# A change to a kernel

A Trainium2 kernel in raw Bass. Each change is traced through the code before it is run; then its result is given, and at the end why.

## The inputs

From the reference program:

~~~python
D_MODEL = 1024
BATCH = 1
SEQ = 1024
DEPTH = 1
CONV_CH = D_MODEL // 2
CONV_WIDTH = 31
DA_HEADS = 4
DA_HEAD_DIM = 64
DA_V_DIM = 2 * DA_HEAD_DIM
ATTN_W = DA_HEADS * DA_V_DIM
N_BRANCH = 2
COL_CONV = 2 * CONV_CH
COL_Q = DA_HEADS * 2 * DA_HEAD_DIM
COL_K = DA_HEADS * 2 * DA_HEAD_DIM
COL_V = ATTN_W
COL_GATE = N_BRANCH * D_MODEL
IN_COLS = COL_CONV + COL_Q + COL_K + COL_V + COL_GATE
N_GROUPS = 4
EXPERTS_PER_GROUP = 8
N_EXPERTS = N_GROUPS * EXPERTS_PER_GROUP
TOP_K_IN_GROUP = 2
D_EXPERT = D_MODEL // 2
Q_BLOCK = 128
ROW_BLOCK = 128
EPS = 1e-6
HEAD_DIM = 64
RWKV_HEADS = 4
RWKV_N = 64
RWKV_W = RWKV_HEADS * RWKV_N
RWKV_DECAY_RANK = 64
RWKV_AAA_RANK = 64
RWKV_GATE_RANK = 128
RWKV_LN_EPS = 64e-5
MLSTM_HEADS = 4
MLSTM_DV = 64
MLSTM_DK = 32
MLSTM_W = MLSTM_HEADS * MLSTM_DV
MLSTM_CONV = 4
MLSTM_CHUNK = 64
GATE_SOFTCAP = 15.0
SWA_Q_HEADS = 4
SWA_KV_HEADS = 2
SWA_WINDOW = 128
SWA_W = SWA_Q_HEADS * HEAD_DIM
SWA_KV_W = SWA_KV_HEADS * HEAD_DIM
FOX_HEADS = 4
def setup_inputs(seed=0):
    out = dict(first_inputs(seed))
    for name, value in second_inputs(seed + 1).items():
        if name != "x":
            out[name + "_2"] = value
    return out
def setup_inputs(seed=0):
    import zlib
    import numpy as np
    out = dict(_drawn_inputs(seed))
    spreads = {}
    factors = {'lambda_q1': 3.038,
     'b_router_group': 3.118,
     'b_router_expert': 3.335,
     'rwkv_w_up_2': 4.029,
     'rwkv_ln_b_2': 6.377,
     'mlstm_conv_b_2': 4.361,
     'mlstm_b_i_2': 8.0,
     'swa_sinks_2': 42.885,
     'ffn_conv_b_2': 5.223}
    for name, (base, spread) in spreads.items():
        noise = np.random.default_rng([zlib.crc32(name.encode()), seed]).standard_normal(out[name].shape)
        drawn = base * np.exp(spread * noise) if base else spread * noise
        out[name] = jnp.asarray(drawn.astype(out[name].dtype))
    for name, factor in factors.items():
        out[name] = (out[name] * factor).astype(out[name].dtype)
    return out
~~~

## The kernel

This version passes the check below. Parts that the changes do not touch are left out, as marked.

~~~python
import math
from contextlib import ExitStack
import numpy as np
import concourse.bass as bass
from concourse import mybir
F32 = mybir.dt.float32
F32R = mybir.dt.float32r
I32 = mybir.dt.int32
U32 = mybir.dt.uint32
ACT = mybir.ActivationFunctionType
ALU = mybir.AluOpType
AX = mybir.AxisListType.X
P = 128
S = 1024
D = 1024
NT = S // P
KT = D // P
HALF = 512
EPS = 1e-6
# ... lines 20 to 35 left out
DFF = 2816
FFT = DFF // P
# ... lines 38 to 96 left out
    def __init__(self, nc, A, out, ctx):
        self.nc, self.A, self.out, self.ctx = nc, A, out, ctx
        self.ps = ctx.enter_context(nc.psum_tensor("banks", [P, 8, HALF], F32))
        self.sems = []
        self.tables = {}
# ... lines 102 to 110 left out
    def sem(self, name):
        self.sems.append(self.nc.alloc_semaphore(name))
        return self.sems[-1]
# ... lines 114 to 117 left out
    def sb(self, scope, name, shape, dt=F32, side=None):
        return scope.enter_context(self.nc.sbuf_tensor(name, shape, dt, side=side))
    @staticmethod
    def fetch_rows(sp, first, weight, *landed):
        for b in range(2):
            sp.dma_start(first[:, b, :], weight[0][b * P:(b + 1) * P, 0:HALF]).then_inc(landed[b % len(landed)], 16)
    def dram(self, name, shape, dt=F32):
        return self.nc.dram_tensor(name, shape, dt).ap()
# ... lines 126 to 129 left out
        tile, row, _ = self.vplaces[name]
# ... lines 131 to 134 left out
    nc, A = K.nc, K.A
    tiles = vector_places()[1]
    x_landed = [K.sem(f"x_landed{h}") for h in range(2)]
    zeroed, landed, const_landed = K.sem("rows_zeroed"), K.sem("rows_landed"), K.sem("const_landed")
    turned, lam_landed, lam_dot, lam_exp = K.sem("rows_turned"), K.sem("lam_landed"), K.sem("lam_dot"), K.sem("lam_exp")
    squared, meaned, rooted = K.sem("n1_squared"), K.sem("n1_meaned"), K.sem("n1_rooted")
    loads = 0
    with ExitStack() as scope, nc.Block() as block:
        rows = K.sb(scope, "vector_rows", [P, tiles, P])
# ... lines 144 to 147 left out
        junk = K.sb(scope, "n1_junk", [P, D])
        ss = K.row_squares
# ... lines 150 to 170 left out
        def _(pe):
            pe.wait_ge(const_landed, 16)
            pe.wait_ge(landed, 16 * len(sources))
            for t in range(tiles):
                mm = nc.tensor.transpose(K.ps[:, 0, t * P:(t + 1) * P], rows[:, t, :], K.const("ident"))
            mm.then_inc(turned, 1)
# ... lines 177 to 213 left out
def norm_and_turn(K, tag, x, gain, hi, lo, room, landed=None, keep=None):
    nc = K.nc
    squared, meaned, rooted, rated, begun = (K.sem(f"{tag}_{n}") for n in ("squared", "meaned", "rooted", "rated", "begun"))
    scaled, turned, gained, rounded = (K.sem(f"{tag}_{n}") for n in ("scaled", "turned", "gained", "rounded"))
    with ExitStack() as scope, nc.Block() as block:
        junk = None if landed is None else K.sb(scope, f"{tag}_junk", [P, D])
        ss = K.row_squares
        rstd = K.sb(scope, f"{tag}_rstd", [P, NT])
        xn = K.sb(scope, f"{tag}_xn", [P, 2, D])
# ... lines 223 to 226 left out
            def _(sp):
                sp.dma_start(keep.rearrange("(t p) d -> p t d", p=P), x[:]).then_inc(x_kept, 16)
                sp.wait_ge(x_kept, 16)
# ... lines 230 to 259 left out
            def times_gain(t, b):
                dve.wait_ge(turned, t + 3)
                nc.vector.tensor_tensor(whole[:, b], K.ps[:, 2 * b:2 * b + 2, :].rearrange("p c (k n) -> p (c k) n", n=P),
                                        gain.unsqueeze(2).to_broadcast([P, KT, P]), ALU.mult).then_inc(gained, 1)
            def rest(t, b):
                tokens = bass.ds(t * P, P)
                dve.wait_ge(rounded, t + 1)
                nc.vector.tensor_tensor(lo[:, :, tokens], whole[:, b], hi[:, :, tokens].bitcast(F32), ALU.subtract)
                dve.drain()
# ... lines 269 to 294 left out
    def __init__(self, K, tag, x, rstd, gain, hi, lo, whole, xn):
        self.K, self.x, self.rstd, self.gain, self.hi, self.lo, self.xn = K, x, rstd, gain, hi, lo, xn
        self.whole = whole.rearrange("p b (k n) -> p b k n", k=KT)
        self.scaled, self.turned, self.gained, self.rounded, self.parted = (K.sem(f"{tag}_{n}") for n in
            ("scaled", "turned", "gained", "rounded", "parted"))
# ... lines 300 to 315 left out
    def times_gain(self, dve, t):
        b = t % 2
        dve.wait_ge(self.turned, t + 1)
        self.K.nc.vector.tensor_tensor(self.whole[:, b], self.K.ps[:, 4 + 2 * b:6 + 2 * b, :].rearrange("p c (k n) -> p (c k) n", n=P),
                                       self.gain.unsqueeze(2).to_broadcast([P, KT, P]), ALU.mult).then_inc(self.gained, 1)
    def rest(self, dve, t):
        tokens = slice(t * P, (t + 1) * P)
        dve.wait_ge(self.rounded, t + 1)
        self.K.nc.vector.tensor_tensor(self.lo[:, :, tokens], self.whole[:, t % 2], self.hi[:, :, tokens].bitcast(F32),
                                       ALU.subtract).then_inc(self.parted, 1)
        dve.drain()
# ... lines 327 to 343 left out
    def first_units(self, pe, split, banks, w_hi, w_lo, projected, halves=True):
        mm = self.K.nc.tensor.matmul
# ... lines 346 to 370 left out
        self.y, self.junk, self.weights, self.dest, self.results, self.keep = y, junk, weights, dest, results, keep
        self.SLOTS = y.shape[1]
        self.gathered = [K.sem(f"{tag}_gathered{t}") for t in range(NT)]
        self.added, self.squared, self.meaned, self.rooted, self.rated = (K.sem(f"{tag}_{n}") for n in
            ("added", "squared", "meaned", "rooted", "rated"))
        self.x_kept = K.sem(f"{tag}_x_kept")
# ... lines 377 to 388 left out
    def square(self, act, q):
        for t in (2 * q, 2 * q + 1):
            act.wait_ge(self.added, t + 1)
            self.K.nc.scalar.activation(self.junk, self.x[:, t, :], ACT.Square, accum_out=self.rstd[:, t:t + 1])
            act.drain()
        act.sem_inc(self.squared, 1)
    def root(self, act, q):
        pair = self.rstd[:, 2 * q:2 * q + 2]
        act.wait_ge(self.meaned, q + 1)
        self.K.nc.scalar.activation(pair, pair, ACT.Sqrt).then_inc(self.rooted, 1)
# ... lines 399 to 459 left out
def project_columns(K, tag, weight, h_hi, h_lo, units, slabs, norm, w, gates=None, stores=None, beside=None):
# ... lines 461 to 465 left out
    landed = [K.sem(f"{tag}_landed{b}") for b in range(2)]
    rounded, split, projected, chunked, kept, gates_kept = (K.sem(f"{tag}_{n}") for n in
        ("rounded", "split", "projected", "chunked", "kept", "gates_kept"))
    SLOTS = 4
    stored = [K.sem(f"{tag}_stored{b}") for b in range(SLOTS)] if stores else []
    with ExitStack() as scope, nc.Block() as block:
        w_hi = K.sb(scope, f"{tag}_w_hi", [P, 2, KT * P], F32R)
        w_lo = K.sb(scope, f"{tag}_w_lo", [P, 2, KT * P], F32R)
# ... lines 474 to 625 left out
    A_UNITS, SLABS, B_UNITS, SLOTS = 2 * CT, 3, 2 * KT, 4
# ... lines 627 to 635 left out
    landed = [K.sem(f"p_landed{b}") for b in range(2)]
    stored = [K.sem(f"p_stored{b}") for b in range(SLOTS)]
    rounded, split, projected, chunked, kept, gated, convolved = (K.sem(f"p_{n}") for n in
        ("rounded", "split", "projected", "chunked", "kept", "gated", "convolved"))
# ... lines 640 to 655 left out
        w_hi = K.sb(scope, "p_w_hi", [P, 2, KT * P], F32R)
        w_lo = K.sb(scope, "p_w_lo", [P, 2, KT * P], F32R)
        stage = K.sb(scope, "p_stage", [P, SLOTS, HALF])
        c_rstd = K.sb(scope, "cn_rstd", [P, S])
        ss = K.sb(scope, "qk_ss", [P, NT, GROUPS_QK])
        rstd = K.sb(scope, "qk_rstd", [P, NT, GROUPS_QK])
# ... lines 662 to 809 left out
        def _(pool):
            for n in range(CHUNKS_BEFORE + B_UNITS):
                pool.wait_ge(rounded, n + 1)
                nc.gpsimd.tensor_tensor(w_lo[:, n % 2, 0:size(n)], w[:, n % 2, 0:size(n)], w_hi[:, n % 2, 0:size(n)].bitcast(F32),
                                        ALU.subtract).then_inc(split, 1)
# ... lines 815 to 833 left out
            def times_gain(t):
                dve.wait_ge(q_turned, t + 1)
                tt(x[:, :, t * P:(t + 1) * P], K.ps[:, 4 + 2 * (t % 2):6 + 2 * (t % 2), :].rearrange("p c (k n) -> p (c k) n", n=P),
                   K.qk_gain[:].unsqueeze(2).to_broadcast([P, 2 * HEADS, P]), ALU.mult).then_inc(q_kept, 1)
# ... lines 838 to 877 left out
def group_norm_and_turn(K, tag, src, groups, gain, dst, gate=None):
# ... lines 879 to 881 left out
    squared, summed, meaned, rooted, scaled, turned, kept = (K.sem(f"{tag}_{n}") for n in
        ("squared", "summed", "meaned", "rooted", "scaled", "turned", "kept"))
    with ExitStack() as scope, nc.Block() as block:
        sq = K.sb(scope, f"{tag}_sq", [P, 2, width])
        ss = K.sb(scope, f"{tag}_ss", [P, NT, groups])
        rstd = K.sb(scope, f"{tag}_rstd", [P, NT, groups])
        xn = K.sb(scope, f"{tag}_xn", [P, 2, width])
# ... lines 889 to 947 left out
def soft_attention(K, tag, q_tiles, k_tiles, values, v_col, dv, o, paired, exps_room, turned_room, decay=None):
    nc = K.nc
    pairs = q_tiles.shape[1]
# ... lines 951 to 969 left out
        low = K.sb(scope, f"{tag}_low", [P, 2, NT])
# ... lines 971 to 1152 left out
            def fill(dst, value):
                ones = K.const("ones")[0:HD, 0:1].to_broadcast([HD, S])
                for n in range(4):
                    nc.vector.tensor_scalar(dst[other(n % 2), n, :], ones, value, None, ALU.mult)
# ... lines 1157 to 1182 left out
    nc, A = K.nc, K.A
# ... lines 1184 to 1188 left out
    landed = [K.sem(f"m_landed{b}") for b in range(2)]
# ... lines 1190 to 1192 left out
     o_split) = (K.sem(f"m_{n}") for n in ("rounded", "split", "projected", "gated", "conv_rounded", "conv_split", "squared", "summed",
                                           "meaned", "rooted", "scaled", "turned", "gained", "o_rounded", "o_split"))
    with ExitStack() as scope, nc.Block() as block:
        w_hi = K.sb(scope, "m_w_hi", [P, 2, CT * P], F32R)
        w_lo = K.sb(scope, "m_w_lo", [P, 2, CT * P], F32R)
# ... lines 1198 to 1201 left out
        ss = K.sb(scope, "m_ss", [P, NT, HEADS])
        rstd = K.sb(scope, "m_rstd", [P, NT, HEADS])
# ... lines 1204 to 1249 left out
            def fill(n):
                act.wait_ge(landed[n % 2], 16 * (n // 2) + 16)
                nc.scalar.activation(w_hi[:, n % 2, :], w[:, n % 2, :], ACT.Copy).then_inc(rounded, 1)
# ... lines 1253 to 1271 left out
        def _(pool):
            for n in range(2 * C):
                pool.wait_ge(rounded, n + 1)
                nc.gpsimd.tensor_tensor(w_lo[:, n % 2, :], w[:, n % 2, :], w_hi[:, n % 2, :].bitcast(F32), ALU.subtract).then_inc(split, 1)
# ... lines 1276 to 1299 left out
            def rest(t):
                dve.wait_ge(o_rounded, t + 1)
                tt(o_lo[:, :, t * P:(t + 1) * P], whole[:, t % 2].rearrange("p (k n) -> p k n", n=P), o_hi[:, :, t * P:(t + 1) * P].bitcast(F32), ALU.subtract).then_inc(o_split, 1)
# ... lines 1303 to 1329 left out
    nc, A = K.nc, K.A
    NL = GROUPS + EXPERTS
    landed, slab_landed = [K.sem(f"wo_landed{b}") for b in range(2)], [K.sem(f"wo_slab_landed{b}") for b in range(2)]
    x_landed, rounded, split, slab_rounded, slab_split, chunked, projected = (K.sem(f"wo_{n}") for n in
        ("x_landed", "rounded", "split", "slab_rounded", "slab_split", "chunked", "projected"))
    added, squared, meaned, rooted, scaled, turned, kept, routed, biased = (K.sem(f"r_{n}") for n in
        ("added", "squared", "meaned", "rooted", "scaled", "turned", "kept", "routed", "biased"))
    r_landed = K.sem("r_landed")
    stored = [K.sem(f"r_stored{b}") for b in range(2)]
    with ExitStack() as scope, nc.Block() as block:
        w, v = K.sb(scope, "wo_w", [P, 2, HALF]), K.sb(scope, "wo_v", [P, 2, HALF])
        def raw(k):
            return first[:, k, :] if k < 2 else w[:, k % 2, :]
        w_hi, w_lo = (K.sb(scope, f"wo_w_{part}", [P, 2, HALF], F32R) for part in ("hi", "lo"))
# ... lines 1344 to 1472 left out
            def add(t):
                dve.wait_ge(projected, NT + t)
                tt(x[:, t, HALF:D], x[:, t, HALF:D], K.ps[:, t % 2, :], ALU.add).then_inc(added, 1)
# ... lines 1476 to 1503 left out
    def __init__(self, K, scope):
        self.K = K
        self.ring = K.sb(scope, "e_ring", [P, self.SLOTS, D])
        self.landed = [K.sem(f"e_landed{s}") for s in range(self.SLOTS)]
        self.x = K.sb(scope, "e_x", [P, 2, D])
        self.gathered = [K.sem(f"e_gathered{b}") for b in range(2)]
# ... lines 1510 to 1528 left out
        def _(dve):
            nc.vector.memset(nothing[:], 0.0).then_inc(zeroed, 1)
        @block.sync
        def _(sp):
            sp.wait_ge(zeroed, 1)
            width = nothing.shape[1]
            sp.dma_start(results[sure * P:ROWS].rearrange("(p b) (c d) -> p (b c) d", p=P, d=width),
                         nothing[:].unsqueeze(1).to_broadcast([P, (BLOCKS - sure) * D // width, width])).then_inc(cleared, 16)
# ... lines 1537 to 1667 left out
        def _(pool):
            pool.wait_ge(indexed, 1)
            for b in range(2):
                pool.indirect_dma_start(experts.x[:, b, :], None, expert_rows, bass.IndirectOffsetOnAxis(ap=index[:, b:b + 1], axis=0)) \
                    .then_inc(experts.gathered[b], 16)
# ... lines 1673 to 1703 left out
def run_experts(K, rows, index, expert_of_block, pairs, results, experts, cleared, z_first):
    nc, A = K.nc, K.A
    SLOTS, PARTS, LEAD = ExpertWeights.SLOTS, 8, 4
# ... lines 1707 to 1713 left out
    with ExitStack() as scope, nc.Block() as block:
# ... lines 1715 to 1751 left out
            def load(name, block, i, b, j):
                n, slot, _ = stream(i, b, j)
                e = experts.expert(sp, expert_of_block, block)
                experts.load(sp, name, e, range(slot, slot + 4), n + 1, w_split)
# ... lines 1756 to 1841 left out
        def _(act):
# ... lines 1843 to 1847 left out
            def round_step(i, b, j):
                n, slot, part = stream(i, b, j)
# ... lines 1850 to 1902 left out
            for b in range(2):
                act.wait_ge(stored[b], used * 16 + 16)
                act.sem_inc(ended, 1)
        @block.vector
        def _(dve):
            tt = nc.vector.tensor_tensor
            def split_w(n, slot, part):
                dve.wait_ge(w_rounded, n + 1)
                tt(w_lo[:, part, :], experts.ring[:, slot, :], w_hi[:, part, :].bitcast(F32), ALU.subtract).then_inc(w_split, 1)
            def split_x(n, b):
                dve.wait_ge(x_rounded, n + 1)
                tt(xT_lo[:, b], x_banks, xT_hi[:, b].bitcast(F32), ALU.subtract).then_inc(x_kept, 1)
# ... lines 1915 to 1919 left out
            def split_mid(blocks):
                dve.wait_ge(mid_rounded, blocks)
                tt(midT_lo[:].rearrange("p k n -> p (k n)"), mid_bank, midT_hi[:].rearrange("p k n -> p (k n)").bitcast(F32),
                   ALU.subtract).then_inc(mid_kept, 1)
# ... lines 1924 to 1933 left out
            dve.sem_inc(w_split, SLOTS + LEAD)
# ... lines 1935 to 1941 left out
            with dve.Fori(0, BLOCKS // 2) as i:
                with dve.If(i < used):
                    step(i, 0)
                with dve.If(i + 1 < used):
                    step(i, 1)
            for j in range(4):
                if j == 1:
                    gate_up(used * 2, tail(used, 0)[0])
# ... lines 1950 to 2013 stand in the diff
            for t in range(NT):
                sp.wait_ge(added, t + 1)
                sp.dma_start(out[t * P:(t + 1) * P, :], x[:, t, :]).then_inc(stored, 16)
            if not squares:
                sp.wait_ge(stored, 16 * NT)
        @block.tensor
        def _(pe):
            mm = nc.tensor.matmul
            def product(t, b, first, last):
                bank, tokens = K.ps[:, t, :], slice(t * P, (t + 1) * P)
                mm(bank, s_hi[:, b, tokens], w_hi[:, b, :], start=first, stop=False)
                mm(bank, s_hi[:, b, tokens], w_lo[:, b, :], start=False, stop=False)
                return mm(bank, s_lo[:, b, tokens], w_hi[:, b, :], start=False, stop=last)
            def chunk(q, b, s, first=False, last=False):
                pe.wait_ge(split, q * 4 + (2 * b + 6))
                for t in range(NT):
                    if first and s:
                        pe.wait_ge(kept, t + 1)
                    done = product(t, b, first, last)
                    if t == NT - 1:
                        done.then_inc(chunked, 1)
                    elif last:
                        done.then_inc(projected, 1)
            pe.sem_inc(chunked, 2)
# ... lines 2038 to 2046 left out
            with pe.Fori(pairs + 1, LAST - 1) as q:
                for b in range(2):
                    chunk(q, b, 1)
            pe.wait_ge(split, LAST * 4 + 8)
            for t in range(NT):
                for b in range(4):
                    done = product(t, b, False, b == 3)
                done.then_inc(projected, 1)
        @block.scalar
# ... lines 2056 to 2065 stand in the diff
            def row_square(t):
                act.wait_ge(added, t + 1)
                if t:
# ... lines 2069 to 2082 stand in the diff
                if t == NT - 1:
                    act.wait_ge(chunked, depth + 2)
                else:
                    act.wait_ge(projected, t + 1)
                half_square(0, t)
            fill(pairs, 1, 1)
            with act.Fori(1, pairs - 1) as i:
# ... lines 2090 to 2096 stand in the diff
                act.wait_ge(projected, NT + t)
                half_square(1, t)
                act.wait_ge(meaned, t + 1)
                nc.scalar.activation(rstd[:, t:t + 1], rstd[:, t:t + 1], ACT.Sqrt).then_inc(rooted, 1)
                if squares and t:
                    row_square(t - 1)
            if squares:
                row_square(NT - 1)
                act.wait_ge(row_squared, NT)
        @block.vector
        def _(dve):
            tt = nc.vector.tensor_tensor
            def rest(q, b, slot, raw, c):
# ... lines 2110 to 2123 stand in the diff
            rest(pairs, 0, 0, w[:, 0, :], 0)
            dve.wait_ge(gain_landed, 16)
            for t in range(NT):
                times_gain(0, t)
            rest(pairs, 1, 1, w[:, 1, :], 1)
            with dve.Fori(1, pairs - 1) as i:
                for b in range(2):
                    rest(i + pairs, b, b, w[:, b, :], i * 2 + b)
            for b in range(2):
                rest(LAST, b, 2 + b, w[:, b, :], depth - 2 + b)
            nc.vector.tensor_scalar(ss[:, 0, :], ss[:, 0, :], 1.0 / D, EPS, ALU.mult, ALU.add)
            dve.wait_ge(x_landed, 16)
            dve.drain()
            for t in range(NT):
                times_gain(1, t)
                nc.vector.scalar_tensor_tensor(rstd[:, t:t + 1], ss[:, 1, t:t + 1], 1.0 / D, ss[:, 0, t:t + 1], ALU.mult, ALU.add) \
                    .then_inc(meaned, 1)
                dve.wait_ge(rooted, t + 1)
                nc.vector.reciprocal(rstd[:, t:t + 1], rstd[:, t:t + 1])
                dve.drain()
# ... lines 2144 to 2149 stand in the diff
    KH, NH, RING = KT // 2, NT // 2, 5
    LAST = FFT - 1
    order = [(0, 1), (0, 2), (1, 1), (1, 2), (0, 5), (0, 6), (0, 7), (0, 3), (1, 5), (0, 4), (1, 6), (1, 3), (1, 7)] \
        + [step for j in range(2, FFT) for step in ((j, 1), (j - 1, 4), (j, 5), (j, 6), (j, 2), (j, 3), (j, 7))] + [(LAST, 4)]
    at = {step: n for n, step in enumerate(order)}
    landed = [K.sem(f"u_landed{b}") for b in range(2)]
    scaled, turned, gained, own_rounded, own_parted, lowered, chained, crossed, sum_rounded, sum_parted = (K.sem(f"u_{n}") for n in
        ("scaled", "turned", "gained", "own_rounded", "own_parted", "lowered", "chained", "crossed", "sum_rounded", "sum_parted"))
    meaned, rooted, rated = (K.sem(f"u_{n}") for n in ("meaned", "rooted", "rated"))
    summed, rounded, split, made, copied, x_taken, b_taken, c_taken, d_taken, kept, filtered, gelued, done, stored, fetched = (
        K.sem(f"u_{n}") for n in ("summed", "rounded", "split", "made", "copied", "x_taken", "b_taken", "c_taken", "d_taken",
                                  "kept", "filtered", "gelued", "done", "stored", "fetched"))
    ss = K.row_squares
    gain = K.vec("norm_ffn_pre_2", 0, KT)
    with ExitStack() as scope, nc.Block() as block:
        own_hi, own_lo = (K.sb(scope, f"u_own_{part}", [P, 3, KH, HALF], F32R) for part in ("hi", "lo"))
        w = K.sb(scope, "u_w", [P, 2, 2, KT, P])
        w_hi, w_lo = (K.sb(scope, f"u_w_{part}", [P, RING, KH, P], F32R) for part in ("hi", "lo"))
# ... lines 2168 to 2173 left out
        w_sums = [w_sum[:], flat[:, 5 * S:7 * S].rearrange("p (m k n) -> p m k n", m=4, k=KH)]
# ... lines 2175 to 2181 left out
        def bank(j, m):
            return K.ps[:, 4 * (j % 2) + BANK[m], :]
        def left(j, m):
# ... lines 2185 to 2197 left out
        def _(sp):
            def load(j):
                for up_half in range(2):
                    cols = columns(j)
                    sp.dma_start(w[:, j % 2, up_half], w_up[:, :, up_half * DFF + cols.start:up_half * DFF + cols.stop]).then_inc(landed[j % 2], 16)
            def store(j):
                sp.wait_ge(done, j + 1)
                sp.dma_start(rows[columns(j), :], c).then_inc(stored, 16)
            def fetch(b):
                sp.wait_ge(b_taken, FFT - 1 + b)
                sp.dma_start(first[:, b, :], A["ffn_w_down_2"][0][b * P:(b + 1) * P, 0:HALF]).then_inc(fetched, 16)
# ... lines 2209 to 2223 left out
        def _(pe):
# ... lines 2225 to 2233 left out
            def right(part, m, k, q):
# ... lines 2235 to 2240 left out
            def product(j, m, q=None):
# ... lines 2242 to 2257 left out
                out, opens = bank(j, m), m in (1, 7, 5, 6)
# ... lines 2259 to 2285 left out
        def _(pool):
            tt = nc.gpsimd.tensor_tensor
            def lower(u):
                low = slice(0, KH)
# ... lines 2290 to 2292 left out
            def chain(u):
                t, low, high = NH + u, slice(0, KH), slice(KH, KT)
# ... lines 2295 to 2320 left out
        def _(act):
            def fill(n):
# ... lines 2323 to 2336 left out
            def round_own(t):
                act.wait_ge(gained, t + 1)
                if t < NH:
                    out, src = own_hi[:, 0:2, :, t * P:(t + 1) * P], tile_of(t).rearrange("p (h k) n -> p h k n", h=2)
# ... lines 2341 to 2396 left out
            def fill(n):
                if n >= len(order):
                    return
                dve.wait_ge(rounded, n + 1)
                tt(w_lo[:, n % RING], left(*order[n]), w_hi[:, n % RING].bitcast(F32), ALU.subtract).then_inc(split, 1)
            def times_gain(t):
                b = t % 2
                dve.wait_ge(turned, t + 1)
                tt(tile_of(t), K.ps[:, 4 + 2 * b:6 + 2 * b, :].rearrange("p c (k n) -> p (c k) n", n=P),
                   gain.unsqueeze(2).to_broadcast([P, KT, P]), ALU.mult).then_inc(gained, 1)
# ... lines 2407 to 2502 left out
class MixerGates:
# ... lines 2504 to 2513 left out
    def on_sync_first(self, sp):
        Z, R, A = self.Z, self.R, self.K.A
# ... lines 2516 to 2536 left out
    def on_vector(self, dve, m):
# ... lines 2538 to 2540 left out
        CAP, DK = 15.0, 32
# ... lines 2542 to 3142 left out
def rwkv_chunks(K, zm, W, scratch, y, band_rows, out):
    nc = K.nc
    H, N = 4, 64
# ... lines 3146 to 3314 left out
            def root(t):
                act.wait_ge(varied, t + 1)
                nc.scalar.activation(var[:, t % 2], var[:, t % 2], ACT.Sqrt).then_inc(rooted, 1)
# ... lines 3318 to 3423 left out
def first_block(K, x, weights, dest, z_scope):
# ... lines 3425 to 3427 left out
    with ExitStack() as outer:
        nothing, cleared = K.sb(outer, "nothing", [P, 256]), K.sem("e_cleared")
        with ExitStack() as right:
            with ExitStack() as inner:
# ... lines 3432 to 3445 left out
                first = x[:, NT - 1, :].rearrange("p (b n) -> p b n", b=2)
# ... lines 3447 to 3459 left out
def mixers(K, x, combining, h_hi, h_lo, z_first, h_scope, y_scope):
    nc = K.nc
    both = ("hi", "lo")
    R = {name: K.dram(name, (RW, S)) for name in ("fox_q", "fox_k", "swa_q", "swa_k", "mlstm_o")}
# ... lines 3464 to 3470 left out
    with ExitStack() as scope:
        sb = lambda name, shape: K.sb(scope, name, shape)
        gates = sb("z_gates", [P, 3, S])
        Z = {"mlstm": sb("z_mlstm", [P, 2, 3 + S]), "gates": gates[0:4]}
        K.tables["rwkv_consts"] = sb("rwkv_table", [P, K.A["rwkv_consts"].shape[1]])
        with ExitStack() as inner:
            z, zm = K.sb(inner, "z_rwkv", [P, 8, 1 + S]), x
            Z["rwkv"] = z
            W = {"kk": K.sb(inner, "rwkv_kk", [P, 2, S]), "whole": K.sb(inner, "rwkv_whole", [P, 2, S // CHUNK])}
# ... lines 3480 to 3488 left out
            yT = K.sb(y_scope, "yT", [P, KT, S], side="right")
# ... lines 3490 to 3500 left out
        values = Z["values"]
# ... lines 3502 to 3520 left out
def build(nc, A, out):
    with ExitStack() as ctx:
        K = Kernel(nc, A, out, ctx)
        K.place_vectors()
        x_kept, x_mixed = K.dram("x_kept", (S, D)), K.dram("x_mixed", (S, D))
        h_scope, y_scope = ctx.enter_context(ExitStack()), ctx.enter_context(ExitStack())
        with ExitStack() as scope:
# ... lines 3528 to 3532 left out
            h_hi, h_lo = (K.sb(h_scope, f"h2_{part}", [P, KT, S], F32R, side="right") for part in ("hi", "lo"))
            yT = mixers(K, x, (weights, dest, results, x_kept), h_hi, h_lo, z_first, h_scope, y_scope)
        with ExitStack() as scope:
            xn, first = K.sb(scope, "u_xn", [P, 2, S]), K.sb(scope, "u_first", [P, 2, HALF])
            f_rows = K.dram("ffn_rows", (DFF, S))
            with ExitStack() as inner:
# ... lines 3539 to 3552 stand in the diff
        "norm_mix_pre_2", "norm_mix_post_2", "norm_ffn_pre_2", "norm_ffn_post_2", "rwkv_mu_2", "rwkv_w0_2", "rwkv_w_up_2",
        "rwkv_a0_2", "rwkv_a_up_2", "rwkv_g_up_2", "rwkv_k_k_2", "rwkv_k_a_2", "rwkv_r_k_2", "rwkv_ln_w_2", "rwkv_ln_b_2",
        "mlstm_conv_w_2", "mlstm_conv_b_2", "mlstm_b_i_2", "mlstm_b_f_2", "mlstm_norm_2", "swa_sinks_2", "fox_b_f_2", "rel_bias_2",
        "ffn_w_up_2", "ffn_conv_w_2", "ffn_conv_b_2", "ffn_w_down_2"]
def kernel(**inputs):
# ... lines 3558 to 3563 left out
    for name, a in given.items():
        arrays[f"in_{name}_dram"] = a
        A[name] = nc.dram_tensor(f"in_{name}_dram", a.shape, mybir.dt.from_np(a.dtype), kind="ExternalInput").ap()
# ... lines 3567 to 3570 left out
~~~

## The check

Each version is built for the chip and then run in the instruction-level simulator with its race detector on. The run must end, and the outputs must be finite and agree with the reference within bounds. A version can fail by a data race, a semaphore race, a deadlock, NaN or inf, wrong values, a read of memory that it has not written, or a refusal by the build. The simulator fills memory that was never written with NaN and refuses most reads of bytes that still belong to an earlier tile.

## Change 1, to the kernel above

~~~diff
--- before.py
+++ after.py
@@ -1950,64 +1950,42 @@
                 if j == 2:
                     split_mid(used * 2)
                 split_w(*tail(used, j))
-def project_and_add(K, tag, srcT, depth, weight, gain_row, x, y, src, out, squares=False, first=None, rows=None, head=None):
+def project_and_add(K, tag, srcT, depth, weight, gain_row, x, y, src, out, squares=False, aside=None):
     nc = K.nc
     landed = [K.sem(f"{tag}_landed{b}") for b in range(2)]
     gain_landed, x_landed, stored = K.sem(f"{tag}_gain_landed"), K.sem(f"{tag}_x_landed"), K.sem(f"{tag}_stored")
     rounded, split, chunked, projected, squared, kept, meaned, rooted, added, row_squared = (K.sem(f"{tag}_{n}") for n in
         ("rounded", "split", "chunked", "projected", "squared", "kept", "meaned", "rooted", "added", "row_squared"))
     pairs = depth // 2
-    row_landed = [K.sem(f"{tag}_row_landed{b}") for b in range(2)] if rows is not None else None
-    own = 16 if first is None else 0
     ahead = min(NT // 2 + 2, pairs - 1)
     LAST = 2 * pairs - 1
     with ExitStack() as scope, nc.Block() as block:
         w = K.sb(scope, f"{tag}_w", [P, 2, HALF])
-        opening = w if first is None else first
         w_hi, w_lo = (K.sb(scope, f"{tag}_w_{part}", [P, 4, HALF], F32R) for part in ("hi", "lo"))
         s_hi, s_lo = (K.sb(scope, f"{tag}_s_{part}", [P, 4, S], F32R) for part in ("hi", "lo"))
         gain = K.sb(scope, f"{tag}_gain", [P, D])
         junk = K.sb(scope, f"{tag}_junk", [P, D])
         ss = K.sb(scope, f"{tag}_ss", [P, 2, NT])
         rstd = K.sb(scope, f"{tag}_rstd", [P, NT])
-        def source(c):
-            return head[:, c, :] if head is not None and isinstance(c, int) and c < 2 else srcT[:, c, :]
+        if aside is not None:
+            @block.gpsimd
+            def _(pool):
+                aside.on_gpsimd(pool)
         @block.sync
         def _(sp):
             def load(q, b, s, c):
                 row = sp.snap(c * P)
                 sp.wait_ge(split, q * 4 + (2 * b + 1))
                 sp.dma_start(w[:, b, :], weight[0][bass.ds(row, P), s * HALF:(s + 1) * HALF]).then_inc(landed[b], 16)
-            def load_rows(i):
+            K.fetch_rows(sp, w, weight, *landed)
+            with sp.Fori(1, pairs) as i:
                 for b in range(2):
-                    c = 2 * i + b
-                    if i >= 2:
-                        sp.wait_ge(row_landed[b], 16 * (i - 1))
-                    sp.dma_start(srcT[:, c, :], rows[c * P:(c + 1) * P, :]).then_inc(row_landed[b], 16)
-            if first is None:
-                K.fetch_rows(sp, w, weight, *landed)
-            if rows is None:
-                with sp.Fori(1, pairs) as i:
-                    for b in range(2):
-                        load(i, b, 0, i * 2 + b)
-            else:
-                for i in range(1, pairs):
-                    for b in range(2):
-                        sp.wait_ge(split, 4 * i + 2 * b + 1)
-                        sp.dma_start(w[:, b, :], weight[0][(2 * i + b) * P:(2 * i + b + 1) * P, 0:HALF]).then_inc(landed[b], 16)
-                    if i == 1:
-                        load_rows(1)
-                    if i + 1 < pairs:
-                        load_rows(i + 1)
+                    load(i, b, 0, i * 2 + b)
             sp.dma_start(gain[:], gain_row.to_broadcast([P, D])).then_inc(gain_landed, 16)
-            if first is None:
-                sp.dma_start(x[:], src.rearrange("(t p) d -> p t d", p=P)).then_inc(x_landed, 16)
+            sp.dma_start(x[:], src.rearrange("(t p) d -> p t d", p=P)).then_inc(x_landed, 16)
             with sp.Fori(0, ahead) as i:
                 for b in range(2):
                     load(i + pairs, b, 1, i * 2 + b)
-            if first is not None:
-                sp.wait_ge(split, (pairs + NT // 2 - 1) * 4 + 8)
-                sp.dma_start(x[:], src.rearrange("(t p) d -> p t d", p=P)).then_inc(x_landed, 16)
             with sp.Fori(ahead, pairs) as i:
                 for b in range(2):
                     load(i + pairs, b, 1, i * 2 + b)
@@ -2056,10 +2034,10 @@
         def _(act):
             copy = lambda out, a: nc.scalar.activation(out, a, ACT.Copy).then_inc(rounded, 1)
             def fill(q, b, c):
-                act.wait_ge(landed[b], q * 16 + own)
+                act.wait_ge(landed[b], q * 16 + 16)
                 act.wait_ge(chunked, q * 2 + (b + 1))
                 copy(w_hi[:, b, :], w[:, b, :])
-                copy(s_hi[:, b, :], source(c))
+                copy(s_hi[:, b, :], srcT[:, c, :])
             def half_square(s, t):
                 act.drain()
                 nc.scalar.activation(junk[:, 0:HALF], K.ps[:, t, :], ACT.Square, accum_out=ss[:, s, t:t + 1]).then_inc(squared, 1)
@@ -2069,14 +2047,11 @@
                     act.wait_ge(row_squared, t)
                 nc.scalar.activation(junk[:], x[:, t, :], ACT.Square, accum_out=K.row_squares[:, t:t + 1]).then_inc(row_squared, 1)
             for b in range(2):
-                if first is None:
-                    act.wait_ge(landed[b], 16)
-                copy(w_hi[:, b, :], opening[:, b, :])
-                copy(s_hi[:, b, :], source(b))
+                act.wait_ge(landed[b], 16)
+                copy(w_hi[:, b, :], w[:, b, :])
+                copy(s_hi[:, b, :], srcT[:, b, :])
             with act.Fori(1, pairs) as i:
                 for b in range(2):
-                    if rows is not None:
-                        act.wait_ge(row_landed[b], i * 16)
                     fill(i, b, i * 2 + b)
             fill(pairs, 0, 0)
             for t in range(NT):
@@ -2090,7 +2065,7 @@
                 for b in range(2):
                     fill(i + pairs, b, i * 2 + b)
             for b in range(2):
-                act.wait_ge(landed[b], LAST * 16 + own)
+                act.wait_ge(landed[b], LAST * 16 + 16)
                 copy(w_hi[:, 2 + b, :], w[:, b, :])
                 copy(s_hi[:, 2 + b, :], srcT[:, depth - 2 + b, :])
             for t in range(NT):
@@ -2110,14 +2085,14 @@
                 dve.wait_ge(rounded, q * 4 + (2 * b + 1))
                 tt(w_lo[:, slot, :], raw, w_hi[:, slot, :].bitcast(F32), ALU.subtract).then_inc(split, 1)
                 dve.wait_ge(rounded, q * 4 + (2 * b + 2))
-                tt(s_lo[:, slot, :], source(c), s_hi[:, slot, :].bitcast(F32), ALU.subtract).then_inc(split, 1)
+                tt(s_lo[:, slot, :], srcT[:, c, :], s_hi[:, slot, :].bitcast(F32), ALU.subtract).then_inc(split, 1)
             def times_gain(s, t):
                 cols = slice(s * HALF, (s + 1) * HALF)
                 dve.wait_ge(squared, s * NT + t + 1)
                 tt(y[:, t, cols], K.ps[:, t, :], gain[:, cols], ALU.mult).then_inc(kept, 1)
             dve.sem_inc(split, 4)
             for b in range(2):
-                rest(0, b, b, opening[:, b, :], b)
+                rest(0, b, b, w[:, b, :], b)
             with dve.Fori(1, pairs) as i:
                 for b in range(2):
                     rest(i, b, b, w[:, b, :], i * 2 + b)
@@ -2144,6 +2119,260 @@
                 nc.vector.scalar_tensor_tensor(x[:, t, :], y[:, t, :], rstd[:, t:t + 1], x[:, t, :], ALU.mult, ALU.add) \
                     .then_inc(added, 1)
     return stored
+class DownSums:
+    def __init__(self, K, scope, sums):
+        self.K, self.sums = K, sums
+        self.landed, self.stored = [K.sem(f"t_landed{b}") for b in range(2)], K.sem("t_stored")
+        self.raw, self.out = K.sb(scope, "t_raw", [P, 2, 2, D]), K.sb(scope, "t_out", [P, 4, HALF])
+    def on_gpsimd(self, pool):
+        K, tt, out = self.K, self.K.nc.gpsimd.tensor_tensor, self.out
+        weight = K.A["ffn_w_down_2"][0].rearrange("(h k p) n -> p h k n", h=2, p=P)
+        target = self.sums.rearrange("m (k p) n -> p k m n", p=P)
+        def load(k):
+            pool.dma_start(self.raw[:, k % 2], weight[:, :, k, :]).then_inc(self.landed[k % 2], 16)
+        load(0)
+        for k in range(FFT // 2):
+            if k + 1 < FFT // 2:
+                load(k + 1)
+            pool.wait_ge(self.landed[k % 2], 16 * (k // 2 + 1))
+            (b11, b12), (b21, b22) = ([self.raw[:, k % 2, h, c * HALF:(c + 1) * HALF] for c in range(2)] for h in range(2))
+            if k:
+                pool.wait_ge(self.stored, 16 * k)
+            tt(out[:, 0], b12, b11, ALU.subtract)
+            tt(out[:, 2], b22, b12, ALU.subtract)
+            pool.drain()
+            tt(out[:, 1], b22, out[:, 0], ALU.subtract)
+            pool.drain()
+            tt(out[:, 3], b21, out[:, 1], ALU.subtract)
+            pool.drain()
+            pool.dma_start(target[:, k], out[:]).then_inc(self.stored, 16)
+        pool.wait_ge(self.stored, 16 * (FFT // 2))
+def ffn_down(K, f, head, rows, first, sums, y, src, out):
+    nc, A = K.nc, K.A
+    weight, gain_row = A["ffn_w_down_2"][0], A["norm_ffn_post_2"]
+    DEPTH, SLOTS, H = FFT // 2, 4, NT // 2
+    PRODUCTS = (1, 2, 5, 6, 7, 3, 4)
+    steps = [(i, k) for i in range(7) for k in range(DEPTH)]
+    LAST = len(steps) - 1
+    landed, row_landed = ([K.sem(f"fd_{n}{b}") for b in range(SLOTS)] for n in ("landed", "row_landed"))
+    x_landed = [K.sem(f"fd_x_landed{h}") for h in range(2)]
+    gain_landed, stored = K.sem("fd_gain_landed"), K.sem("fd_stored")
+    formed, rounded, split, chunked, ended, copied, c11_kept, u_made, v_made, c22_made, c12_made, c21_made, gained, squared, meaned, rooted, added = (
+        K.sem(f"fd_{n}") for n in ("formed", "rounded", "split", "chunked", "ended", "copied", "c11_kept", "u_made", "v_made", "c22_made",
+                                   "c12_made", "c21_made", "gained", "squared", "meaned", "rooted", "added"))
+    with ExitStack() as scope, nc.Block() as block:
+        w = K.sb(scope, "fd_w", [P, SLOTS, HALF])
+        w_hi, w_lo, s_hi, s_lo = (K.sb(scope, f"fd_{n}", [P, SLOTS, HALF], F32R) for n in ("w_hi", "w_lo", "s_hi", "s_lo"))
+        gain = K.sb(scope, "fd_gain", [P, D])
+        junk = K.sb(scope, "fd_junk", [P, HALF])
+        ss = K.sb(scope, "fd_ss", [P, 2, NT])
+        rstd = K.sb(scope, "fd_rstd", [P, NT])
+        left, right = slice(0, HALF), slice(HALF, D)
+        def block_of(depth, tokens, k):
+            c = depth * DEPTH + k
+            return (head if c < 2 else f)[:, c, tokens * HALF:(tokens + 1) * HALF]
+        def operand(i, k):
+            depth, tokens = {1: (0, 0), 2: (1, 0), 5: (0, 1), 6: (0, 0), 7: (0, 1), 3: (1, 0), 4: (1, 1)}[PRODUCTS[i]]
+            return block_of(depth, tokens, k)
+        def raw(n):
+            return first[:, n, :] if n < 2 else w[:, n % SLOTS, :]
+        def weight_rows(i, k):
+            m = PRODUCTS[i]
+            low, high = slice(k * P, (k + 1) * P), slice((DEPTH + k) * P, (DEPTH + k + 1) * P)
+            return {1: weight[low, left], 2: weight[high, left], 3: weight[high, right]}[m] if m <= 3 else sums[{5: 0, 6: 1, 7: 2, 4: 3}[m], low, :]
+        def bank(i, t):
+            return K.ps[:, (H if PRODUCTS[i] in (5, 3) else 0) + t, :]
+        def x_tile(t):
+            at = 2 + 2 * (t % H)
+            return f[:, at:at + 2, right if t < H else left]
+        def wait_end(eng, i, t):
+            if t == H - 1 and i < 6:
+                eng.wait_ge(chunked, DEPTH * (i + 1))
+            else:
+                eng.wait_ge(ended, (H - 1) * i + t + 1)
+        @block.sync
+        def _(sp):
+            def load(n):
+                i, k = steps[n]
+                if n >= SLOTS + 2:
+                    sp.wait_ge(split, 2 * (n - SLOTS) + 1)
+                sp.dma_start(w[:, n % SLOTS, :], weight_rows(i, k)).then_inc(landed[n % SLOTS], 16)
+            def load_rows(c):
+                before = (c - 2) // SLOTS
+                if before:
+                    sp.wait_ge(row_landed[c % SLOTS], 16 * before)
+                sp.dma_start(f[:, c, :], rows[c * P:(c + 1) * P, :]).then_inc(row_landed[c % SLOTS], 16)
+            def load_x(h):
+                for t in range(h * H, (h + 1) * H):
+                    sp.dma_start(x_tile(t), src[t * P:(t + 1) * P, :].rearrange("p (h n) -> p h n", h=2)).then_inc(x_landed[h], 16)
+            for n in range(2, 6):
+                load_rows(n)
+                load(n)
+            for n in range(6, LAST + 1):
+                load(n)
+                if n < FFT:
+                    load_rows(n)
+                if n == FFT:
+                    sp.dma_start(gain[:], gain_row.to_broadcast([P, D])).then_inc(gain_landed, 16)
+                if n == 5 * DEPTH + SLOTS + 1:
+                    sp.wait_ge(split, 2 * 5 * DEPTH)
+                    load_x(0)
+            sp.wait_ge(formed, 4 * DEPTH)
+            load_x(1)
+            for t in range(NT):
+                sp.wait_ge(added, t + 1)
+                sp.dma_start(out[t * P:(t + 1) * P, :].rearrange("p (h n) -> p h n", h=2), x_tile(t)).then_inc(stored, 16)
+            sp.wait_ge(stored, 16 * NT)
+        @block.tensor
+        def _(pe):
+            mm = nc.tensor.matmul
+            def product(n, t, opens, closes):
+                i, b, tokens = steps[n][0], n % SLOTS, slice(t * P, (t + 1) * P)
+                mm(bank(i, t), s_hi[:, b, tokens], w_hi[:, b, :], start=opens, stop=False, skip_group_check=True)
+                mm(bank(i, t), s_hi[:, b, tokens], w_lo[:, b, :], start=False, stop=False, skip_group_check=True)
+                return mm(bank(i, t), s_lo[:, b, tokens], w_hi[:, b, :], start=False, stop=closes, skip_group_check=True)
+            for n in range(LAST + 1 - SLOTS):
+                i, k = steps[n]
+                m = PRODUCTS[i]
+                pe.wait_ge(split, 2 * n + 2)
+                for t in range(H):
+                    if k == 0 and m != 1 and m != 5:
+                        taken = {2: copied, 6: c11_kept, 7: u_made, 3: v_made, 4: c22_made}[m]
+                        pe.wait_ge(taken, t + 1)
+                    done = product(n, t, k == 0 and m in (1, 5, 6, 7), k == DEPTH - 1)
+                    if t == H - 1:
+                        done.then_inc(chunked, 1)
+                    elif k == DEPTH - 1:
+                        done.then_inc(ended, 1)
+            pe.wait_ge(split, 2 * LAST + 2)
+            for t in range(H):
+                for n in range(LAST + 1 - SLOTS, LAST + 1):
+                    done = product(n, t, False, n == LAST)
+                done.then_inc(ended, 1)
+        @block.scalar
+        def _(act):
+            def fill(n):
+                i, k = steps[n]
+                b = n % SLOTS
+                if n >= SLOTS:
+                    act.wait_ge(chunked, n - SLOTS + 1)
+                if n >= 2:
+                    act.wait_ge(landed[b], 16 * ((n - 2) // SLOTS + 1))
+                nc.scalar.activation(w_hi[:, b, :], raw(n), ACT.Copy).then_inc(rounded, 1)
+                if 2 <= n < FFT:
+                    act.wait_ge(row_landed[n % SLOTS], 16 * ((n - 2) // SLOTS + 1))
+                if 2 <= i <= 5:
+                    act.wait_ge(formed, n - 2 * DEPTH + 1)
+                nc.scalar.activation(s_hi[:, b, :], operand(i, k), ACT.Copy).then_inc(rounded, 1)
+            def square(c, t, values):
+                nc.scalar.activation(junk[:], values, ACT.Square, accum_out=ss[:, c, t:t + 1])
+                act.drain()
+                act.sem_inc(squared, 1)
+            def root(t, n=1):
+                act.wait_ge(meaned, 1 if t < H else t - H + 2)
+                nc.scalar.activation(rstd[:, t:t + n], rstd[:, t:t + n], ACT.Sqrt).then_inc(rooted, 1)
+            for n in range(LAST + 1):
+                fill(n)
+                if n == DEPTH - 1 + SLOTS - 1:
+                    for t in range(H):
+                        wait_end(act, 0, t)
+                        nc.scalar.activation(y[:, t, right], bank(0, t), ACT.Copy).then_inc(copied, 1)
+                if n == 2 * DEPTH - 1 + SLOTS:
+                    for t in range(H):
+                        wait_end(act, 1, t)
+                        square(0, t, bank(1, t))
+                if n == 5 * DEPTH - 1 + SLOTS + 2:
+                    for t in range(H):
+                        act.wait_ge(c22_made, t + 1)
+                        square(1, H + t, y[:, H + t, right])
+                if n == 6 * DEPTH - 1 + SLOTS + 2:
+                    for t in range(H):
+                        act.wait_ge(c12_made, t + 1)
+                        square(1, t, y[:, t, right])
+                    root(0, H)
+            for t in range(H, NT):
+                act.wait_ge(c21_made, t - H + 1)
+                square(0, t, y[:, t, left])
+                root(t)
+        @block.vector
+        def _(dve):
+            tt, stt = nc.vector.tensor_tensor, nc.vector.scalar_tensor_tensor
+            def form(n):
+                if n > LAST or not 2 <= steps[n][0] <= 5:
+                    return
+                i, k = steps[n]
+                a11, a12, a21, a22 = block_of(0, 0, k), block_of(1, 0, k), block_of(0, 1, k), block_of(1, 1, k)
+                out, one, other, op = {5: (a21, a21, a22, ALU.add), 6: (a11, a21, a11, ALU.subtract),
+                                       7: (a21, a22, a11, ALU.subtract), 3: (a12, a12, a11, ALU.subtract)}[PRODUCTS[i]]
+                dve.drain()
+                tt(out, one, other, op).then_inc(formed, 1)
+            def rest(n):
+                i, k = steps[n]
+                b = n % SLOTS
+                dve.wait_ge(rounded, 2 * n + 1)
+                tt(w_lo[:, b, :], raw(n), w_hi[:, b, :].bitcast(F32), ALU.subtract).then_inc(split, 1)
+                dve.wait_ge(rounded, 2 * n + 2)
+                tt(s_lo[:, b, :], operand(i, k), s_hi[:, b, :].bitcast(F32), ALU.subtract).then_inc(split, 1)
+            def times_gain(t, half, squares):
+                dve.wait_ge(squared, squares)
+                tt(y[:, t, half], y[:, t, half], gain[:, half], ALU.mult)
+            def add(t):
+                at = x_tile(t)
+                dve.wait_ge(rooted, 1 if t < H else t - H + 2)
+                nc.vector.reciprocal(rstd[:, t:t + 1], rstd[:, t:t + 1])
+                dve.drain()
+                stt(at, y[:, t, :].rearrange("p (h n) -> p h n", h=2), rstd[:, t:t + 1], at, ALU.mult, ALU.add).then_inc(added, 1)
+            for n in range(LAST + 1):
+                form(n + 1)
+                rest(n)
+                if n == 2 * DEPTH - 1 + SLOTS:
+                    dve.wait_ge(gain_landed, 16)
+                    for t in range(H):
+                        wait_end(dve, 1, t)
+                        tt(y[:, t, left], bank(1, t), gain[:, left], ALU.mult).then_inc(c11_kept, 1)
+                if n == 4 * DEPTH - 1 + SLOTS - 1:
+                    dve.wait_ge(copied, H)
+                    for t in range(H):
+                        wait_end(dve, 3, t)
+                        tt(y[:, H + t, left], bank(3, t), y[:, t, right], ALU.add).then_inc(u_made, 1)
+                if n == 4 * DEPTH - 1 + SLOTS + 1:
+                    dve.drain()
+                    for t in range(H):
+                        tt(y[:, H + t, right], bank(2, t), y[:, H + t, left], ALU.add).then_inc(v_made, 1)
+                if n == 5 * DEPTH - 1 + SLOTS:
+                    dve.drain()
+                    for t in range(H):
+                        wait_end(dve, 4, t)
+                        tt(y[:, H + t, right], bank(4, t), y[:, H + t, right], ALU.add).then_inc(c22_made, 1)
+                if n == 5 * DEPTH - 1 + SLOTS + 4:
+                    for t in range(H):
+                        times_gain(H + t, right, H + t + 1)
+                    nc.vector.tensor_scalar(ss[:, 1, H:NT], ss[:, 1, H:NT], 1.0 / D, EPS, ALU.mult, ALU.add)
+                if n == 6 * DEPTH - 1 + SLOTS:
+                    dve.drain()
+                    for t in range(H):
+                        wait_end(dve, 5, t)
+                        tt(y[:, t, right], bank(5, t), y[:, H + t, left], ALU.add).then_inc(c12_made, 1)
+                if n == LAST - 2:
+                    dve.wait_ge(squared, 3 * H)
+                    tt(rstd[:, 0:H], ss[:, 0, 0:H], ss[:, 1, 0:H], ALU.add)
+                    dve.drain()
+                    nc.vector.tensor_scalar(rstd[:, 0:H], rstd[:, 0:H], 1.0 / D, EPS, ALU.mult, ALU.add).then_inc(meaned, 1)
+                    for t in range(H):
+                        times_gain(t, right, 3 * H)
+            dve.wait_ge(x_landed[0], 16 * H)
+            dve.drain()
+            for t in range(H):
+                add(t)
+            dve.wait_ge(x_landed[1], 16 * H)
+            for t in range(H, NT):
+                wait_end(dve, 6, t - H)
+                dve.drain()
+                tt(y[:, t, left], bank(6, t - H), y[:, t, left], ALU.add).then_inc(c21_made, 1)
+                dve.wait_ge(squared, 3 * H + t - H + 1)
+                stt(rstd[:, t:t + 1], ss[:, 0, t:t + 1], 1.0 / D, ss[:, 1, t:t + 1], ALU.mult, ALU.add).then_inc(meaned, 1)
+                times_gain(t, left, 3 * H + t - H + 1)
+                add(t)
 def ffn_up(K, x, sums, xn, first, rows, x_stored):
     nc, A = K.nc, K.A
     w_up = A["ffn_w_up_2"].rearrange("o (k p) n -> p (o k) n", p=P)
@@ -3539,14 +3768,15 @@
                 offset = -(-nc.sbuf_base // 32) * 32
                 room = K.sb(inner, "x_and_y", [P, 2 * NT, D])
                 y, x = room[:, 0:NT, :], room[:, NT:2 * NT, :]
-                mixed = project_and_add(K, "o2", yT, KT, A["w_out_2"], A["norm_mix_post_2"], x, y, src=x_kept,
-                                        out=x_mixed, squares=True)
+                w_sums = K.dram("down_sums", (4, DFF // 2, HALF))
+                with ExitStack() as aside:
+                    mixed = project_and_add(K, "o2", yT, KT, A["w_out_2"], A["norm_mix_post_2"], x, y, src=x_kept,
+                                            out=x_mixed, squares=True, aside=DownSums(K, aside, w_sums))
                 y_scope.close()
                 sums = nc.alloc_sbuf_tensor_at("u_sums", [P, NT // 2, 2, 2 * KT, P], F32R, offset=offset)
                 ffn_up(K, x, sums, xn, first, f_rows, mixed)
             f, y = K.sb(scope, "f", [P, FFT, S]), K.sb(scope, "fd_y", [P, NT, D])
-            project_and_add(K, "fd", f, FFT, A["ffn_w_down_2"], A["norm_ffn_post_2"], f[:, 0:NT, :], y, src=x_mixed, out=out,
-                            first=first, rows=f_rows, head=xn)
+            ffn_down(K, f, xn, f_rows, first, w_sums, y, x_mixed, out)
 _INS = ["x", "attn_norm_g", "w_in", "conv_dw_w", "conv_dw_b", "conv_ln_g", "conv_ln_b", "w_conv_out", "q_norm_g", "k_norm_g",
         "lambda_q1", "lambda_k1", "lambda_q2", "lambda_k2", "subln_g", "w_attn_out", "w_out", "ffn_norm_g", "w_router_group",
         "b_router_group", "w_router_expert", "b_router_expert", "w_gate_e", "w_up_e", "w_down_e", "w_in_2", "w_out_2",
~~~

### Trace

1. The hunks in order.
 - `project_and_add` loses `first`, `rows`, `head` and gains `aside`. Its `w`, `landed`, `srcT` indices and x load become the plain ones.
 - `DownSums` is new: Pool DMAs into `t_raw` [P,2,2,1024], subtractions into `t_out` [P,4,512], stores to DRAM `down_sums`; semaphores `t_landed0/1`, `t_stored`.
 - `ffn_down` is new: seven half-size products, banks 0-7, four-slot `fd_w`, `fd_w_hi/lo`, `fd_s_hi/lo`, in-place sums in `f` and `head`, and its own semaphores.
 - `build` runs the aside beside "o2" and calls `ffn_down`.

2. `project_and_add` without the old options. `fetch_rows` posts 16 on each `landed[b]`. The opening act waits 16, and `fill(q, b, c)` waits `q * 16 + 16`: q=1 gives 32, the second load of that slot. The last pair waits `LAST * 16 + 16`. These match one load per q. Closed.

3. Does `DownSums` overwrite live bytes? k=0: load(0), load(1), wait 16 on landed[0], T1 and T3, drain, T2, drain, `out[:, 3]`, drain, store. k=1: load(2) refills slot 0, whose reads ended at the drain. `pool.wait_ge(self.stored, 16 * k)` holds the output writes until the previous store landed. k=10: no further load, landed[0] reaches 96 = 16*(5+1). The final wait is 176 for 11 stores. All operands are SBUF, legal on Pool. Closed.

4. Space at "o2". room 64, `yT` 32, xn 8, first 4, w 4, w parts 16, s parts 32, gain and junk 8, aside 24: 192 KiB beside small tensors. The old "fd" had f 88, y 32, xn and first 12, w 4, parts 48, gain and junk 8: also 192 KiB. The new "fd" is f 88, y 32, 12, w 8, parts 32, gain 4, junk 2: 178 KiB. Other live tensors are on omitted lines, so no exact total can be formed.

5. Algebra. FFT=22, DEPTH=11, SLOTS=4, H=4, 77 steps, LAST=76. `form` makes a21+a22, then that minus a11, then a22 minus it (a11-a21), then a12 minus it. `down_sums` holds T1, T2, T3 and b21-T2. Product 2 adds onto 1 (C11), 3 onto 5, and 4 onto 7. U = P6+P1, V = P5+U, C22 = P7+V, C12 = (P5+P3)+U, C21 = (P7+P4)+U. The signs agree. Products 1, 5, 6 and 7 open their groups; 2, 3 and 4 accumulate by design.

6. Streams. load(6) writes slot 2 after split 5, which is w_lo of step 2. load(8) writes slot 0 after split 9, w_lo of step 4. Act at n=8 waits 16*(6//4+1)=32 on landed[0], the second load there. load(76) waits split 145. load_rows(21) waits 16*4 on row_landed[1], where rows 5, 9, 13 and 17 went. Closed.

7. Are the in-place sums and x loads safe? form(22) runs at DVE iteration 21 and reads chunk 11, whose landing act had seen before rounded 24. form(44) rewrites a21[0] after rest(22) read it. x tiles 0-3 go to chunks 2-9 right after split 110, past the last read of a21 at n=54. Tiles 4-7 go left after formed 44, when the last form has read a11. Closed.

8. Do act and DVE meet on a PSUM bank? At n == 25 act runs `square(0, t, bank(1, t))`. DVE at n == 25 runs `tt(y[:, t, left], bank(1, t), gain[:, left], ALU.mult)`. Each has only `wait_end(..., 1, t)`, DVE also gain_landed. The removed path waited on `squared` first. Nothing orders these two reads of banks 0-3. The Trainium skill's PSUM page says ScalarE and VectorE reads of one bank and quadrant at the same time collide. This is a possible conflict; whether it occurs depends on the timing.

9. PE against those reads: product 6 at n=33 waits split 68, so act has passed fill(33) and hence its drained squares, and `c11_kept` covers DVE. Product 2 waits `copied`, act's read of P1. Product 7 waits `u_made`, 3 waits `v_made`, and 4 waits `c22_made`. Closed.

10. Counts of `ended` and `chunked`. Each of the first six products gives 3 `ended` and 11 `chunked`. The tail gives ended 19 to 22, and `wait_end(6, 0..3)` asks for 19 to 22. chunked ends at 73, and fill(76) asks for 73. Closed.

11. Early epilogues. n=13: act waits chunked 11, and PE completes step 10 without needing fill(14). n=46: DVE waits chunked 44, and PE needs only split 88. n=58: chunked 55, given split 110. n=60: act waits c22_made, which DVE posts at iteration 58 from fills 0-58. n=62: DVE waits squared 5 to 8, posted by act at 60. All progress.

12. The late epilogue. Act's condition `n == 6 * DEPTH - 1 + SLOTS + 2` is 66-1+4+2 = 71. After fill(71), rounded has 144. Act waits c12_made 1..4, which DVE gives at iteration 69 with chunked 66; this passes. squared becomes 12. Then `root(0, H)` executes `act.wait_ge(meaned, 1)`.

13. Who posts the first `meaned`? DVE's `if n == LAST - 2` is n == 74, after `rest(74)`. The other `meaned` increments come after the whole loop. To get there DVE must pass rest(72), whose first wait is `dve.wait_ge(rounded, 2 * n + 1)` = 145.

14. Can rounded reach 145? Only fill(72) posts the 145th, and act issues it in its own stream after `root(0, H)`. Act therefore waits for meaned 1 while DVE waits for rounded 145. PE stops at step 72 for split 146, and sync at load(76) for split 145, since DVE has posted 144. No other engine increments either semaphore. The cycle holds on every schedule.

15. Ranking. Step 8's unordered bank reads come earlier but need coincident timing and a detector that counts reads against reads. Steps 12-14 need only the numbers 71 and 74 and are certain. The forecast is a hang in `ffn_down`, with act in `root(0, H)` and DVE in `rest(72)`.

Verdict before the run: it deadlocks (chance of passing: 3 in 100).

### Result

The version failed with a data race.

~~~text
PsumBankConflict: PSUM bank conflict (core 0): DVE READ(banks) and the earlier Activation READ(banks) both use PSUM bank 0, partitions 0-31, and nothing orders them: the earlier instruction is Activation instruction #2003 and engine DVE is only synchronized with Activation instructions through #2002.
Prior Instruction I-23069 : ACT Activation wait:S[fd_ended]>=4 out=[dt.float32@fd_junk_set:[[512, 128], [1, 512]], dt.float32@fd_ss_set:[[16, 128], [1, 1]]] in=[dt.float32@banks_set:[[4096, 128], [1, 512]], 0, 1, 0] func=ActivationFunctionType.Square 
Current Instruction I-23504 : DVE TensorTensor wait:S[fd_ended]>=4 out=[dt.float32@fd_y_set:[[8192, 128], [1, 512]]] in=[dt.float32@banks_set:[[4096, 128], [1, 512]], dt.float32@fd_gain_set:[[1024, 128], [1, 512]]] op=AluOpType.mult  update:S[fd_c11_kept]++1
~~~

## Trying a fix

Step 8 found this: Activation #2003 is `square(0, 0, bank(1, 0))`; DVE's `c11_kept` multiply, synchronized only through #2002, shares its `fd_ended` >= 4. DVE must wait for `squared`. The separate cycle of steps 12 to 14 also needs `root(0, H)` moved after the fills.

~~~diff
--- before.py
+++ after.py
@@ -2290,5 +2290,5 @@
                         act.wait_ge(c12_made, t + 1)
                         square(1, t, y[:, t, right])
-                    root(0, H)
+            root(0, H)
             for t in range(H, NT):
                 act.wait_ge(c21_made, t - H + 1)
@@ -2330,4 +2330,5 @@
                     for t in range(H):
                         wait_end(dve, 1, t)
+                        dve.wait_ge(squared, t + 1)
                         tt(y[:, t, left], bank(1, t), gain[:, left], ALU.mult).then_inc(c11_kept, 1)
                 if n == 4 * DEPTH - 1 + SLOTS - 1:
~~~

Each `squared` increment follows a drain, so DVE reads bank t only after act has finished there, and act at 25 waits for nothing of DVE. With `root(0, H)` after fill(76), DVE reaches 74, finds `squared` at 12 and posts `meaned`. The counts of `squared`, `meaned` and `rooted` stay as they were, and no space is added. The remaining risk is a later fault that the early stop hid, such as an unordered access or a numeric bound. Chance of passing: 82 in 100.

The patched version passed the check.

The pass confirms that, with both edits in place, no reported fault remains; it was not run on a chip. The added wait cures the race and gives up only the overlap of the two reads of one bank. The kept `wait_end(dve, 1, t)` is redundant, since `squared` at t + 1 already implies that end. The try says that act at 25 waits for nothing of DVE. That is too wide: `fill(25)` waits for `formed` at 4, but DVE posts that at iteration 24, before the added wait, so no cycle arises. Moving `root(0, H)` breaks the cycle by recount, but no run tested that hunk alone. No further place to mend shows in the printed lines.

## Why change 1 failed

The wait on `ended` orders both readers after PE, not against each other. The message and the Trainium skill's PSUM page give the rule: two engines on one bank and quadrant need an order, reads included. The old `project_and_add` had it, since `times_gain` waits for `squared`, which `half_square` posts. A chip would be exposed too: the page reports a collision error and mostly wrong data for overlapping reads.

The trace in hindsight. Step 8 found the exact pair and step 15 misranked it: "need coincident timing and a detector that counts reads against reads". The detector does count them, and it needs a missing order, not a measured overlap. Step 8's closing remark that the conflict "depends on the timing" holds for a collision on a chip, but not for this check. The place is reached at n = 25, long before act stalls at 71 and DVE at 72, so the verdict named the later of two faults.

The hang of steps 12 to 14 holds on recount, though no run shows it, since the race ended the first run. In the patched version `root(0, H)` stands after the fill loop, so `rounded` reaches 154 without waiting for `meaned`.

To carry over. When two of TensorE, ScalarE and VectorE access one PSUM bank in the same 32-partition quadrant, reads included, look for an order between those two accesses, direct or through other semaphores. A wait on the matmul that two readers share orders neither reader against the other. Rank such a pair by where the program reaches it, not by how likely the overlap seems.
